# A change to a kernel

A Trainium2 kernel in Tile. Each change is traced through the code before it is run; then its result is given, and at the end why.

## The inputs

From the reference program:

~~~python
D_MODEL = 1024
BATCH = 1
SEQ = 256
DEPTH = 1
CTX_LEN = 256
GRID_W = 64
F_GROUPS = 4
F_GROUP_DIM = 128
F_DIM = F_GROUPS * F_GROUP_DIM
NQK_HEADS = 4
NV_HEADS = 8
DK = 128
DV = 128
QK_DIM = NQK_HEADS * DK
V_DIM = NV_HEADS * DV
QKV_DIM = 2 * QK_DIM + V_DIM
CONV_K = 3
CHUNK = 64
BETA_OFF = QKV_DIM
A_OFF = BETA_OFF + 2 * NV_HEADS
GDN_IN_COLS = A_OFF + 2 * NV_HEADS
Z_OFF = GDN_IN_COLS
F_OFF = Z_OFF + V_DIM
GA_OFF = F_OFF + F_DIM
GB_OFF = GA_OFF + D_MODEL
IN_COLS = GB_OFF + D_MODEL
N_EXPERTS = 32
TOP_K = 4
D_EXPERT = D_MODEL
SWIGLU_ALPHA = 1.702
SWIGLU_LIMIT = 7.0
MOE_BLOCK = 128
EPS = 1e-6
kernel_name = 'hybrid_fnet_gdn_moe_dit_block'
_drawn_inputs = setup_inputs
def setup_inputs(seed: int = 0) -> dict:
    key = jax.random.key(seed)
    ks = jax.random.split(key, 32)
    D = D_MODEL
    nrm = lambda k, shape, s: jax.random.normal(k, shape, jnp.float32) * s
    dt = jnp.exp(jax.random.uniform(ks[11], (DEPTH, 2, NV_HEADS), jnp.float32, math.log(1e-3), math.log(1e-1)))
    return {
        'x': nrm(ks[0], (BATCH, SEQ, D), 1.0),
        'c': nrm(ks[1], (BATCH, D), 1.0),
        'ctx': nrm(ks[2], (BATCH, CTX_LEN, D), 1.0),
        'c_ctx': nrm(ks[3], (D,), 1.0),
        'w_mod': nrm(ks[4], (DEPTH, D, 6 * D), 0.5 * D ** -0.5),
        'b_mod': nrm(ks[5], (DEPTH, 6 * D), 0.02),
        'norm1_g': 1.0 + nrm(ks[6], (DEPTH, D), 0.05),
        'norm2_g': 1.0 + nrm(ks[7], (DEPTH, D), 0.05),
        'w_in': nrm(ks[8], (DEPTH, D, IN_COLS), D ** -0.5),
        'conv_w': nrm(ks[9], (DEPTH, CONV_K, CONV_K, QKV_DIM), 1.0 / CONV_K),
        'a_log': jnp.log(jax.random.uniform(ks[10], (DEPTH, 2, NV_HEADS), jnp.float32, 1.0, 16.0)),
        'dt_bias': dt + jnp.log(-jnp.expm1(-dt)),
        'gdn_norm_g': 1.0 + nrm(ks[12], (DEPTH, DV), 0.05),
        'w_fourier_out': nrm(ks[13], (DEPTH, F_DIM, D), F_DIM ** -0.5),
        'w_gdn_out': nrm(ks[14], (DEPTH, V_DIM, D), V_DIM ** -0.5),
        'w_merge_out': nrm(ks[15], (DEPTH, D, D), D ** -0.5),
        'w_router': nrm(ks[16], (DEPTH, D, N_EXPERTS), D ** -0.5),
        'b_router': nrm(ks[17], (DEPTH, N_EXPERTS), 0.01),
        'w_gate': nrm(ks[18], (DEPTH, N_EXPERTS, D, D_EXPERT), D ** -0.5),
        'b_gate': nrm(ks[19], (DEPTH, N_EXPERTS, D_EXPERT), 0.01),
        'w_up': nrm(ks[20], (DEPTH, N_EXPERTS, D, D_EXPERT), D ** -0.5),
        'b_up': nrm(ks[21], (DEPTH, N_EXPERTS, D_EXPERT), 0.01),
        'w_down': nrm(ks[22], (DEPTH, N_EXPERTS, D_EXPERT, D), D_EXPERT ** -0.5),
        'b_down': nrm(ks[23], (DEPTH, N_EXPERTS, D), 0.01),
        'final_norm_g': 1.0 + nrm(ks[24], (D,), 0.05),
    }
def setup_inputs(seed=0):
    import zlib
    import numpy as np
    out = dict(_drawn_inputs(seed))
    spreads = {}
    factors = {'ctx': 4.506,
     'c_ctx': 5.917,
     'norm1_g': 3.125,
     'gdn_norm_g': 6.589,
     'b_router': 40.194,
     'b_gate': 64.0,
     'b_up': 64.0,
     'b_down': 64.0,
     'norm2_g': 6.104}
    for name, (base, spread) in spreads.items():
        noise = np.random.default_rng([zlib.crc32(name.encode()), seed]).standard_normal(out[name].shape)
        drawn = base * np.exp(spread * noise) if base else spread * noise
        out[name] = __import__('jax').numpy.asarray(drawn.astype(out[name].dtype))
    for name, factor in factors.items():
        out[name] = (out[name] * factor).astype(out[name].dtype)
    return out
~~~

## The kernel

This version passes the check below. Parts that the changes do not touch are left out, as marked.

~~~python
from contextlib import ExitStack
import numpy as np
import concourse.bass as bass
import concourse.tile as tile
from concourse import mybir
from concourse._compat import with_exitstack
F32 = mybir.dt.float32
U32 = mybir.dt.uint32
AF = mybir.ActivationFunctionType
ALU = mybir.AluOpType
AX = mybir.AxisListType
PSUM = bass.MemoryType.PSUM
D = 1024
EPS = 1e-6
DK = 128
NE = 32
CAP = 64
NPG = 16
KOFF, QOFF, VOFF, BOFF, ZOFF, FOFF, GAOFF, GBOFF = 512, 0, 1024, 2048, 2080, 3104, 3616, 4640
_C = {}
_o = 0
for _n, _w in (("ident", 128), ("mle", 128), ("mge", 128), ("mgt", 128), ("mlt", 128), ("par0", 128), ("par1", 128),
               ("cgt", 64), ("clt", 64), ("cle", 64), ("cge", 64), ("sel", 32), ("before", 128), ("ones", 128),
               ("iota", 64), ("cl", 1024), ("cc", 128), ("sc", 128)):
    _C[_n] = (_o, _w)
    _o += _w
NCST = _o
NEARLY = _C["cl"][0]
def _constants():
    a = np.zeros((128, NCST), np.float32)
    def put(n, v):
        o, w = _C[n]
        a[:, o:o + w] = v
    t = np.arange(128)[:, None]
    i = np.arange(128)[None, :]
    same = (t // 64) == (i // 64)
    put("ident", t == i)
    put("mle", same & (t <= i))
    put("mge", same & (t >= i))
    put("mgt", same & (t > i))
    put("mlt", same & (t < i))
    put("par0", np.broadcast_to(t < 64, (128, 128)))
    put("par1", np.broadcast_to(t >= 64, (128, 128)))
    j = np.arange(64)[None, :]
    tl = t % 64
    put("cgt", tl > j)
    put("clt", tl < j)
    put("cle", tl <= j)
    put("cge", tl >= j)
    put("sel", (t % 32) == np.arange(32)[None, :])
    put("before", t < i)
    put("ones", 1.0)
    put("iota", np.broadcast_to(j, (128, 64)))
    pos = np.arange(256)
    ang = 2.0 * np.pi * ((pos[:, None] * pos[None, :]) % 256) / 256.0
    cs = np.concatenate([np.cos(ang), np.sin(ang)], axis=1) / 16.0
    put("cl", cs.reshape(2, 128, 512).transpose(1, 0, 2).reshape(128, 1024))
    ang = 2.0 * np.pi * ((t * i) % 128) / 128.0
    put("cc", np.cos(ang) / np.sqrt(128.0))
    put("sc", -np.sin(ang) / np.sqrt(128.0))
    return a
@with_exitstack
def hybrid_block(es: ExitStack, tc: tile.TileContext, cst, x, c, ctx, c_ctx, w_mod, b_mod, norm1_g, norm2_g, w_in,
                 conv_w, a_log, dt_bias, gdn_norm_g, w_fourier_out, w_gdn_out, w_merge_out, w_router, b_router,
                 w_gate, b_gate, w_up, b_up, w_down, b_down, final_norm_g, out, dbg=None, upto=99):
    nc = tc.nc
    V, A, G, PE, SP = nc.vector, nc.scalar, nc.gpsimd, nc.tensor, nc.sync
    mm = PE.matmul
    cp = es.enter_context(tc.tile_pool(name="cp", bufs=1))
    pg = es.enter_context(tc.tile_pool(name="pg", bufs=NPG))
    t1 = es.enter_context(ExitStack())
    tmp = t1.enter_context(tc.tile_pool(name="tmp", bufs=2))
    ps = t1.enter_context(tc.tile_pool(name="ps", bufs=1, space=PSUM))
    _nb = {"pj": 2, "tp": 2, "sc": 4}
    def P(tag):
        return ps.tile([128, 512], F32, name="ps_" + tag, tag=tag, bufs=_nb[tag])
    def T(tag, bufs=2, n=512):
        return tmp.tile([128, n], F32, name=tag, tag=tag, bufs=bufs)
    def page(name):
        return pg.tile([128, 2048], F32, name=name, tag="pg")
    def load(src, name, eng=None):
        t_ = page(name)
        n = src.shape[1]
        (eng or SP).dma_start(out=t_.rearrange("p (a b) -> p a b", a=n), in_=src)
        return t_.rearrange("p (a b) -> p a b", a=n)
    def kview(w):
        return w.rearrange("(k p) n -> p k n", p=128)
    x0_pg = load(x[0].rearrange("(t p) d -> p t d", p=128), "x0_pg")
    ctx_pg = load(ctx[0].rearrange("(t p) d -> p t d", p=128), "ctx_pg")
    rows_a = T("vT", 2)[:, 0:128]
    rows_b = T("vT", 2)[0:56, 0:128]
    cw_rows = conv_w[0].rearrange("a b (j p) -> (a b j) p", p=128)
    A.dma_start(out=rows_b[16:24, :], in_=c[0].rearrange("(k p) -> k p", p=128))
    A.dma_start(out=rows_b[24:32, :], in_=c_ctx.rearrange("(k p) -> k p", p=128))
    A.dma_start(out=rows_b[32:40, :], in_=norm1_g[0].rearrange("(k p) -> k p", p=128))
    A.dma_start(out=rows_b[40:56, :], in_=b_mod[0, 0:2048].rearrange("(k p) -> k p", p=128))
    A.dma_start(out=rows_b[0:16, :], in_=cw_rows[128:144])
    cs = cp.tile([128, NEARLY], F32, name="cs")
    A.dma_start(out=cs, in_=cst[:, 0:NEARLY])
    A.dma_start(out=rows_a, in_=cw_rows[0:128])
    wm = [load(w_mod[0, k * 128:(k + 1) * 128, 0:2048].rearrange("p (a n) -> p a n", a=4), "wm") for k in range(8)]
    def C(n):
        o, w = _C[n]
        return cs[:, o:o + w]
    ident = C("ident")
    alog_b = cp.tile([128, 16], F32, name="alog_b")
    dtb_b = cp.tile([128, 16], F32, name="dtb_b")
    gng_b = cp.tile([128, 128], F32, name="gng_b")
    A.dma_start(out=alog_b, in_=a_log.rearrange("l d h -> l (d h)").broadcast_to([128, 16]))
    A.dma_start(out=dtb_b, in_=dt_bias.rearrange("l d h -> l (d h)").broadcast_to([128, 16]))
    A.dma_start(out=gng_b, in_=gdn_norm_g.broadcast_to([128, 128]))
    wba = cp.tile([128, 8, 32], F32, name="wba")
    A.dma_start(out=wba, in_=kview(w_in[0])[:, :, BOFF:BOFF + 32])
    wr = cp.tile([128, 8, 32], F32, name="wr")
    A.dma_start(out=wr, in_=kview(w_router[0]))
    def win(off, name):
        return [load(kview(w_in[0])[:, 4 * i:4 * i + 4, off:off + 512], name) for i in range(2)]
    colv = cp.tile([128, 184], F32, name="colv")
    p = P("tp")
    PE.transpose(p[:, 128:184], rows_b, ident[:56, :56])
    PE.transpose(p[:, 0:128], rows_a, ident)
    V.tensor_copy(colv, p[:, 0:184])
    def cw(tap, j):
        o = tap * 16 + j
        return colv[:, o:o + 1]
    scT = cp.tile([128, 8, 32], F32, name="scT")
    V.memset(scT, 0.0)
    A.activation(scT[:, :, 0:2], colv[:, 144:160].rearrange("p (s k) -> p k s", s=2), AF.Silu)
    pm = P("sc")
    for k in range(8):
        for j in range(4):
            mm(pm[32 * j:32 * j + 32, :], scT[:, k, :], wm[k][:, j, :], start=(k == 0), stop=(k == 7))
    mrow = T("mg", 3)
    A.copy(mrow, pm)
    pt = P("tp")
    for q in range(4):
        PE.transpose(pt[:, q * 128:(q + 1) * 128], mrow[:, q * 128:(q + 1) * 128], ident)
    sh1 = cp.tile([128, 8, 2], F32, name="sh1")
    a1 = cp.tile([128, 8, 2], F32, name="a1")
    ptv = pt.rearrange("p (cc w jj m) -> p w jj cc m", cc=4, w=2, jj=2)
    for w, dst in ((0, sh1), (1, a1)):
        V.tensor_tensor(out=dst.rearrange("p (jj cc) s -> p jj cc s", jj=2), in0=ptv[:, w, :, :, 0:2],
                        in1=colv[:, 168 + 8 * w:176 + 8 * w].rearrange("p (jj cc s) -> p jj cc s", jj=2, s=1).broadcast_to([128, 2, 4, 2]),
                        op=ALU.add)
    V.scalar_tensor_tensor(out=a1, in0=a1, scalar=1.0, in1=colv[:, 160:168].rearrange("p (k s) -> p k s", s=1).broadcast_to([128, 8, 2]),
                           op0=ALU.add, op1=ALU.mult)
    mh = cp.tile([128, 16], F32, name="mh")
    V.memset(mh, -0.5)
    ss = cp.tile([128, 4], F32, name="ss")
# ... lines 150 to 154 left out
    rstd = cp.tile([128, 4], F32, name="rstd")
    V.tensor_scalar(ss, ss, 1.0 / D, EPS, op0=ALU.mult, op1=ALU.add)
    G.tensor_tensor(out=rstd, in0=ss, in1=mh[:, 0:4], op=ALU.pow)
    xn = [page("xnc").rearrange("p (t d) -> p t d", t=2), page("xnx").rearrange("p (t d) -> p t d", t=2)]
# ... lines 159 to 161 left out
    uT = [page("uT0").rearrange("p (k t) -> p k t", k=4), page("uT1").rearrange("p (k t) -> p k t", k=4)]
    def u(k):
        return uT[k // 4][:, k % 4, :]
    for k in range(8):
        p = P("tp")
        for s in range(2):
            for t in range(2):
                PE.transpose(p[:, (2 * s + t) * 128:(2 * s + t + 1) * 128], xn[s][:, t, k * 128:(k + 1) * 128], ident)
        for s in range(2):
            m = 1 - s
            if k % 2 == 0:
                A.activation(u(k)[:, 256 * s:256 * s + 256], p[:, 256 * s:256 * s + 256], AF.Identity,
                             bias=sh1[:, k, m:m + 1], scale=a1[:, k, m:m + 1])
            else:
                V.tensor_scalar(u(k)[:, 256 * s:256 * s + 256], p[:, 256 * s:256 * s + 256], a1[:, k, m:m + 1],
                                sh1[:, k, m:m + 1], op0=ALU.mult, op1=ALU.add)
    if dbg:
        dbg("uT0", uT[0]); dbg("uT1", uT[1])
    if upto <= 1:
        return
    p = P("sc")
    for k in range(8):
        j = k % 4
        mm(p[32 * j:32 * j + 32, :], wba[:, k, :], u(k), start=(k < 4), stop=(k >= 4))
    bap = T("mg", 3)
    A.copy(bap, p)
    p = P("sc")
    for t in range(4):
        mm(p[:, t * 32:(t + 1) * 32], bap[:, t * 128:(t + 1) * 128], C("sel"), start=True, stop=True)
    ba = cp.tile([128, 4, 32], F32, name="ba")
    V.tensor_copy(ba, p[:, 0:128].rearrange("p (t n) -> p t n", t=4))
    def sm(name, *shape):
        return cp.tile([128, *shape], F32, name=name)
# ... lines 195 to 199 left out
    zz = sm("zz", 4, 16)
    V.tensor_tensor(out=zz, in0=ba[:, :, 16:32], in1=dtb_b.rearrange("p (o n) -> p o n", o=1).broadcast_to([128, 4, 16]), op=ALU.add)
    e1 = sm("e1", 4, 16)
    A.activation(e1, zz, AF.Abs)
    A.activation(e1, e1, AF.Exp, scale=-1.0)
# ... lines 205 to 207 left out
    A.activation(lnw, w1, AF.Ln)
    V.scalar_tensor_tensor(out=e1, in0=w1, scalar=-1.0, in1=e1, op0=ALU.add, op1=ALU.subtract)
    V.reciprocal(w1, w1)
    V.tensor_mul(e1, e1, w1)
    V.tensor_sub(lnw, lnw, e1)
    V.scalar_tensor_tensor(out=zz, in0=zz, scalar=0.0, in1=lnw, op0=ALU.max, op1=ALU.add)
    nea = sm("nea", 16)
    A.activation(nea, alog_b, AF.Exp)
    lg = sm("lg", 4, 16)
    V.scalar_tensor_tensor(out=lg, in0=zz, scalar=-1.0, in1=nea.rearrange("p (o n) -> p o n", o=1).broadcast_to([128, 4, 16]),
                           op0=ALU.mult, op1=ALU.mult)
    p = P("sc")
    for d in range(2):
        r = lg[:, :, 8 * d:8 * d + 8]
        mm(p[:, 32 * d:32 * d + 32], C("mle" if d == 0 else "mge"), r, start=True, stop=True)
        mm(p[:, 64 + 32 * d:96 + 32 * d], C("mgt" if d == 0 else "mlt"), r, start=True, stop=True)
        mm(p[:, 128 + 64 * d:192 + 64 * d], C("par0" if d == 0 else "par1"), lg, start=True, stop=True)
    ex = sm("ex", 256)
    A.activation(ex, p[:, 0:256], AF.Exp)
    egc = ex[:, 0:64].rearrange("p (d t h) -> p d t h", d=2, t=4)
    erest = ex[:, 64:128].rearrange("p (d t h) -> p d t h", d=2, t=4)
    ege = ex[:, 128:256].rearrange("p (q t n) -> p q t n", q=2, t=4)
    def conv(raw, has_ctx, j, dst):
        w_ = 512 if has_ctx else 256
        o = 256 if has_ctx else 0
        acc = T("acc", 3)
        A.activation(acc[:, :w_], raw[:, :w_], AF.Copy, scale=cw(4, j))
        def tap(ov, iv, wap):
            V.scalar_tensor_tensor(out=ov, in0=iv, scalar=wap, in1=ov, op0=ALU.mult, op1=ALU.add)
        if has_ctx:
            tap(acc[:, 1:256], raw[:, 0:255], cw(3, j))
# ... lines 239 to 241 left out
        for dr in (-1, 0, 1):
            for dc in (-1, 0, 1):
                if dr == 0 and dc == 0:
                    continue
                r0, r1 = max(0, -dr), min(4, 4 - dr)
# ... lines 247 to 251 left out
    for h in range(4):
        p = P("pj")
        for k in range(8):
            mm(p, wk[k // 4][:, k % 4, h * 128:(h + 1) * 128], u(k), start=(k == 0), stop=(k == 7))
        conv(p, True, 4 + h, kT[:, h, :])
    ktok = page("ktok").rearrange("p (t n) -> p t n", t=4)
    ssk = sm("ssk", 16)
    for t in range(4):
        p = P("tp")
        for h in range(4):
            PE.transpose(p[:, h * 128:(h + 1) * 128], kT[:, h, t * 128:(t + 1) * 128], ident)
        A.copy(ktok[:, t, :], p)
        sq = T("bv", 2, 1024)[:, 0:512]
        G.tensor_tensor(out=sq, in0=ktok[:, t, :], in1=ktok[:, t, :], op=ALU.mult)
        V.tensor_reduce(out=ssk[:, 4 * t:4 * t + 4], in_=sq.rearrange("p (h n) -> p h n", h=4), axis=AX.X, op=ALU.add)
# ... lines 267 to 274 left out
        V.tensor_tensor(out=bn[:, d].rearrange("p t (h o) -> p t h o", o=2),
                        in0=beta[:, :, 8 * d:8 * d + 8].rearrange("p t (h o) -> p t h o", o=2), in1=nkb, op=ALU.mult)
        V.tensor_tensor(out=bn2[:, d].rearrange("p t (h o) -> p t h o", o=2),
                        in0=bn[:, d].rearrange("p t (h o) -> p t h o", o=2), in1=nkb, op=ALU.mult)
    V.scalar_tensor_tensor(out=cf, in0=bn2, scalar=-1.0, in1=egc, op0=ALU.mult, op1=ALU.mult)
# ... lines 280 to 288 left out
    if dbg:
        dbg("kT", kT); dbg("lg", lg); dbg("beta", beta); dbg("nk", nk); dbg("ex", ex); dbg("mix", mix)
    def bc3(ap, a, b):
        return ap.rearrange("p (o n) -> p o n", o=1).broadcast_to([128, a, b])
    kkm = page("kkm").rearrange("p (d m n) -> p d m n", d=2, n=64)
    for t2 in range(2):
# ... lines 295 to 301 left out
        for d in range(2):
            V.tensor_tensor(out=kkm[:, d, 8 * t2:8 * t2 + 8, :], in0=p.rearrange("p (m n) -> p m n", n=64),
                            in1=bc3(C("cgt" if d == 0 else "clt"), 8, 64), op=ALU.mult)
    def decay(t, d, lhs, col):
        r = T("rr", 2)
        G.tensor_tensor(out=r.rearrange("p (h n) -> p h n", h=8),
                        in0=lg[:, t, 8 * d:8 * d + 8].rearrange("p (h o) -> p h o", o=1).broadcast_to([128, 8, 64]),
                        in1=bc3(C(col), 8, 64), op=ALU.mult)
        e = P("sc")
        mm(e, C(lhs), r, start=True, stop=True)
        dd = T("ye", 2)
        A.activation(dd, e, AF.Exp)
        return dd.rearrange("p (g o n) -> p g o n", g=4, o=2)
# ... lines 315 to 353 left out
        V.tensor_tensor(out=qm.rearrange("p (m n) -> p m n", n=64), in0=p.rearrange("p (m n) -> p m n", n=64),
                        in1=bc3(C("cle" if d == 0 else "cge"), 8, 64), op=ALU.mult)
# ... lines 356 to 451 left out
    A.dma_start(out=dft, in_=cst[:, NEARLY:NCST])
# ... lines 453 to 471 left out
    S = None
    for s in range(2):
        for n in range(4):
# ... lines 475 to 478 left out
            R = [slice(64 * hf[d], 64 * hf[d] + 64) for d in range(2)]
# ... lines 480 to 484 left out
            Sn = None if last else tmp.tile([128, 2, 1024], F32, name="S", tag="S", bufs=2)
            for g in range(2):
# ... lines 487 to 512 left out
                if not last:
                    for d in range(2):
# ... lines 515 to 519 left out
                        if first:
                            A.copy(Sn[:, d, 512 * g:512 * g + 512], p)
                        else:
                            for hl in range(4):
                                h = 4 * g + hl
                                V.scalar_tensor_tensor(out=Sn[:, d, h * 128:h * 128 + 128], in0=S[:, d, h * 128:h * 128 + 128],
                                                       scalar=ege[:, hf[d], ti[d], 8 * d + h:8 * d + h + 1], in1=p[:, hl * 128:hl * 128 + 128],
                                                       op0=ALU.mult, op1=ALU.add)
                if s == 1:
                    p = P("sc")
                    for hl in range(4):
                        h = 4 * g + hl
                        for d in range(2):
                            mm(p[R[d], hl * 128:hl * 128 + 128], qk[R[d], d, ch[d] // 2, h, :], ysb[R[d], hl * 128:hl * 128 + 128], start=True, stop=True)
                    isb = T("isb", 2)
                    A.copy(isb, p)
                    p = P("sc")
                    for kl in range(2):
                        kh = 2 * g + kl
                        for d in range(2):
                            o = (ti[d] - 2) * 128 + 64 * hf[d]
                            mm(p[R[d], 256 * kl:256 * kl + 256], qT[:, kh, o:o + 64], S[:, d, kh * 256:kh * 256 + 256], start=True, stop=True)
                    for hl in range(4):
                        h = 4 * g + hl
                        V.scalar_tensor_tensor(out=o_st[n // 2][:, n % 2, h * 128:h * 128 + 128], in0=p[:, hl * 128:hl * 128 + 128],
                                               scalar=mix[:, 3, st, h:h + 1], in1=isb[:, hl * 128:hl * 128 + 128], op0=ALU.mult, op1=ALU.add)
            S = Sn
            if dbg and st == 3:
                dbg("S4", S)
    if upto <= 5:
        return
    gab = [page("gab0").rearrange("p (j t) -> p j t", j=4), page("gab1").rearrange("p (j t) -> p j t", j=4)]
    for g in range(2):
        wga = win(GAOFF + 512 * g, "wga")
        wgb = win(GBOFF + 512 * g, "wgb")
        for j in range(4):
            p = P("pj")
            for b, w in enumerate((wga, wgb)):
                for k in range(8):
                    mm(p[:, 256 * b:256 * b + 256], w[k // 4][:, k % 4, j * 128:(j + 1) * 128], u(k)[:, 256:512], start=(k == 0), stop=(k == 7))
            A.activation(gab[g][:, j, :], p, AF.Sigmoid)
    mrow2 = []
    for b in range(2):
# ... lines 563 to 566 left out
        A.dma_start(out=br[0:128:32, :], in_=b_mod[0, o:o + 2048].rearrange("(j n) -> j n", j=4))
# ... lines 568 to 571 left out
        mr = T("isb", 2)
        V.tensor_tensor(out=mr, in0=pm, in1=br, op=ALU.add)
        mrow2.append(mr)
    mod_a = page("mod_a").rearrange("p (a n) -> p a n", a=2)
# ... lines 576 to 580 left out
    n2b = T("bv", 2, 1024)
    A.dma_start(out=n2b, in_=norm2_g.broadcast_to([128, 1024]))
    V.scalar_tensor_tensor(out=a2b, in0=a2b, scalar=1.0, in1=n2b, op0=ALU.add, op1=ALU.mult)
    if dbg:
        dbg("mod_a", mod_a); dbg("mod_b", mod_b)
    oo = page("oo").rearrange("p (t v) -> p t v", t=2)
    ms = sm("ms", 2, 8)
    for t in range(2):
        for hh in range(2):
            r = slice(64 * hh, 64 * hh + 64)
            nf, nb = 2 * t + hh, 3 - 2 * t - hh
            V.tensor_tensor(out=oo[r, t, :], in0=o_st[nf // 2][r, nf % 2, :], in1=o_st[nb // 2][r, nb % 2, :], op=ALU.add)
        for h in range(8):
            junk = T("bv", 2, 1024)
            A.activation(junk[:, 0:128], oo[:, t, h * 128:(h + 1) * 128], AF.Square, accum_out=ms[:, t, h:h + 1])
    V.scalar_tensor_tensor(out=ms.rearrange("p t (h o) -> p (t h) o", o=2), in0=ms.rearrange("p t (h o) -> p (t h) o", o=2), scalar=1.0 / DK,
                           in1=epsn.rearrange("p t (h o) -> p (t h) o", o=1).broadcast_to([128, 8, 2]), op0=ALU.mult, op1=ALU.add)
    G.tensor_tensor(out=ms.rearrange("p t h -> p (t h)"), in0=ms.rearrange("p t h -> p (t h)"), in1=mh, op=ALU.pow)
    if dbg:
        dbg("oo", oo)
    ybT = page("ybT").rearrange("p (k t) -> p k t", k=8)
    for t in range(2):
# ... lines 603 to 605 left out
        for hq in range(2):
            p = P("tp")
            for hl in range(4):
                h = 4 * hq + hl
                PE.transpose(p[:, hl * 128:(hl + 1) * 128], oo[:, t, h * 128:(h + 1) * 128], ident)
            A.copy(ybT[:, 4 * hq:4 * hq + 4, t * 128:(t + 1) * 128], p.rearrange("p (k n) -> p k n", k=4))
    wfo = [load(kview(w_fourier_out[0])[:, 2 * i:2 * i + 2, :], "wfo") for i in range(2)]
    wgo = [load(kview(w_gdn_out[0])[:, 2 * i:2 * i + 2, :], "wgo") for i in range(4)]
    mT = page("mT").rearrange("p (k t) -> p k t", k=8)
    for j in range(8):
# ... lines 616 to 621 left out
        V.tensor_tensor(out=mg, in0=p, in1=gab[j // 4][:, j % 4, :], op=ALU.mult)
        G.tensor_tensor(out=mT[:, j, :], in0=mg[:, 0:256], in1=mg[:, 256:512], op=ALU.add)
    wmo = [load(kview(w_merge_out[0])[:, 2 * i:2 * i + 2, :], "wmo") for i in range(4)]
    x_pg = load(x[0].rearrange("(t p) d -> p t d", p=128), "x_pg")
    ss2 = sm("ss2", 2)
    for t in range(2):
        for g in range(2):
# ... lines 629 to 632 left out
            V.tensor_tensor(out=mg, in0=p, in1=g1b[:, 512 * g:512 * g + 512], op=ALU.mult)
            V.tensor_tensor(out=x_pg[:, t, 512 * g:512 * g + 512], in0=x_pg[:, t, 512 * g:512 * g + 512], in1=mg, op=ALU.add)
    if dbg:
        dbg("x1", x_pg)
    h2 = page("h2").rearrange("p (t d) -> p t d", t=2)
    for t in range(2):
        junk = T("bv", 2, 1024)
        A.activation(junk, x_pg[:, t, :], AF.Square, accum_out=ss2[:, t:t + 1])
        V.tensor_scalar(ss2[:, t:t + 1], ss2[:, t:t + 1], 1.0 / D, EPS, op0=ALU.mult, op1=ALU.add)
        G.tensor_tensor(out=ss2[:, t:t + 1], in0=ss2[:, t:t + 1], in1=mh[:, 0:1], op=ALU.pow)
        V.scalar_tensor_tensor(out=h2[:, t, :], in0=x_pg[:, t, :], scalar=ss2[:, t:t + 1], in1=a2b, op0=ALU.mult, op1=ALU.mult)
        V.tensor_tensor(out=h2[:, t, :], in0=h2[:, t, :], in1=sh2b, op=ALU.add)
    h2T = page("h2T").rearrange("p (k t) -> p k t", k=8)
    for t in range(2):
        for kq in range(2):
            p = P("tp")
            for kl in range(4):
                PE.transpose(p[:, kl * 128:(kl + 1) * 128], h2[:, t, (4 * kq + kl) * 128:(4 * kq + kl + 1) * 128], ident)
            A.copy(h2T[:, 4 * kq:4 * kq + 4, t * 128:(t + 1) * 128], p.rearrange("p (k n) -> p k n", k=4))
    p = P("sc")
    for k in range(8):
        j = k % 4
        mm(p[32 * j:32 * j + 32, 0:256], wr[:, k, :], h2T[:, k, :], start=(k < 4), stop=(k >= 4))
    lp = T("mg", 3)
    A.copy(lp[:, 0:256], p[:, 0:256])
    p = P("sc")
    for t in range(2):
        mm(p[:, t * 32:(t + 1) * 32], lp[:, t * 128:(t + 1) * 128], C("sel"), start=True, stop=True)
    brb = sm("brb", 32)
    A.dma_start(out=brb, in_=b_router.broadcast_to([128, 32]))
    lo = sm("lo", 2, 32)
    V.tensor_tensor(out=lo, in0=p[:, 0:64].rearrange("p (t n) -> p t n", t=2), in1=bc3(brb, 2, 32), op=ALU.add)
    m8 = sm("m8", 2, 8)
    ix = cp.tile([128, 2, 8], U32, name="ix")
    ixf = sm("ixf", 2, 8)
    et = sm("et", 2, 4)
    sw = sm("sw", 2)
    msk = sm("msk", 2, 32)
    wt = sm("wt", 2, 32)
    nmx = sm("nmx", 2)
    hot = sm("hot", 4, 32)
    hw = sm("hw", 4, 32)
    iota = C("iota")
    for t in range(2):
        V.max(m8[:, t, :], lo[:, t, :])
        V.max_index(ix[:, t, :], m8[:, t, :], lo[:, t, :])
        V.tensor_copy(ixf[:, t, :], ix[:, t, :])
        V.tensor_scalar_mul(nmx[:, t:t + 1], m8[:, t, 0:1], -1.0)
        A.activation(et[:, t, :], m8[:, t, 0:4], AF.Exp, bias=nmx[:, t:t + 1], accum_out=sw[:, t:t + 1])
        V.reciprocal(sw[:, t:t + 1], sw[:, t:t + 1])
        V.tensor_scalar_mul(et[:, t, :], et[:, t, :], sw[:, t:t + 1])
        V.tensor_tensor(out=hot, in0=bc3(iota[:, 0:32], 4, 32), in1=ixf[:, t, 0:4].rearrange("p (h o) -> p h o", o=1).broadcast_to([128, 4, 32]),
                        op=ALU.is_equal)
        V.tensor_tensor(out=hw, in0=hot, in1=et[:, t, :].rearrange("p (h o) -> p h o", o=1).broadcast_to([128, 4, 32]), op=ALU.mult)
        V.tensor_reduce(out=msk[:, t, :], in_=hot.rearrange("p q e -> p e q"), axis=AX.X, op=ALU.add)
        V.tensor_reduce(out=wt[:, t, :], in_=hw.rearrange("p q e -> p e q"), axis=AX.X, op=ALU.add)
    p = P("sc")
    mm(p[:, 0:32], C("before"), msk[:, 0, :], start=True, stop=True)
    mm(p[:, 32:64], C("before"), msk[:, 1, :], start=True, stop=False)
    mm(p[:, 32:64], C("ones"), msk[:, 0, :], start=False, stop=True)
    posm = sm("posm", 2, 32)
    V.scalar_tensor_tensor(out=posm, in0=p[:, 0:64].rearrange("p (t n) -> p t n", t=2), scalar=1.0, in1=msk, op0=ALU.add, op1=ALU.mult)
    V.tensor_scalar_add(posm, posm, -1.0)
    if dbg:
        dbg("h2", h2); dbg("lo", lo); dbg("wt", wt); dbg("posm", posm)
    if upto <= 6:
        return
    t1.close()
    tmp = es.enter_context(tc.tile_pool(name="tmp2", bufs=2, reuse_waits="tile"))
    ps2 = es.enter_context(tc.tile_pool(name="ps2", bufs=1, space=PSUM, reuse_waits="tile"))
    _nb2 = {"gu": 3, "dn": 1, "tp": 2, "st": 2}
    def Q(tag):
        return ps2.tile([128, 512], F32, name="ps_" + tag, tag=tag, bufs=_nb2[tag])
    bias = tmp.tile([96, 1024], F32, name="bias", bufs=1)
    A.dma_start(out=bias[0:32, :], in_=b_gate[0])
    A.dma_start(out=bias[32:64, :], in_=b_up[0])
    A.dma_start(out=bias[64:96, :], in_=b_down[0])
    fng = tmp.tile([128, 1024], F32, name="fng", bufs=1)
    A.dma_start(out=fng, in_=final_norm_g.rearrange("(o n) -> o n", o=1).broadcast_to([128, 1024]))
    acc = page("acc").rearrange("p (t d) -> p t d", t=2)
    wpad = T("oh", 2)
    V.memset(wpad, 0.0)
    wpv = wpad.rearrange("p (t n) -> p t n", n=128)
    for t in range(2):
        V.tensor_copy(wpv[:, t, 64:96], wt[:, t, :])
    p = Q("tp")
    for t in range(2):
        PE.transpose(p[:, t * 128:(t + 1) * 128], wpv[:, t, :], ident)
    wT0 = T("ow", 2)
    A.copy(wT0[:, 0:256], p[:, 0:256])
    for t in range(2):
        for g in range(2):
            p = Q("st")
            mm(p, wT0[64:96, t * 128:(t + 1) * 128], bias[64:96, 512 * g:512 * g + 512], start=True, stop=True)
            V.tensor_copy(acc[:, t, 512 * g:512 * g + 512], p)
    def prep(j):
        oh = T("oh", 2)
        ohv = oh[:, 0:256].rearrange("p (t e n) -> p t e n", t=2, e=2)
        V.tensor_tensor(out=ohv, in0=iota.rearrange("p (a b n) -> p a b n", a=1, b=1).broadcast_to([128, 2, 2, 64]),
                        in1=posm[:, :, 2 * j:2 * j + 2].rearrange("p t (e o) -> p t e o", o=1).broadcast_to([128, 2, 2, 64]), op=ALU.is_equal)
        ow = T("ow", 2)
        owv = ow[:, 0:512].rearrange("p (t e b n) -> p t e b n", t=2, e=2, b=2)
        for b in range(2):
            G.tensor_tensor(out=owv[:, :, :, b, :], in0=ohv,
                            in1=wt[:, :, 2 * j:2 * j + 2].rearrange("p t (e o) -> p t e o", o=1).broadcast_to([128, 2, 2, 64]), op=ALU.mult)
        xg = T("xg", 2, 1024).rearrange("p (k n) -> p k n", k=8)
        for kq in range(2):
            p = Q("tp")
            for kl in range(4):
                k = 4 * kq + kl
                for t in range(2):
                    mm(p[:, kl * 128:(kl + 1) * 128], h2[:, t, k * 128:(k + 1) * 128], oh[:, 128 * t:128 * t + 128], start=(t == 0), stop=(t == 1))
            A.copy(xg[:, 4 * kq:4 * kq + 4, :], p.rearrange("p (k n) -> p k n", k=4))
        wT = T("wT", 2).rearrange("p (e n) -> p e n", e=2)
        p = Q("tp")
        for e in range(2):
            for t in range(2):
                PE.transpose(p[:, (2 * e + t) * 128:(2 * e + t + 1) * 128], ow[:, 256 * t + 128 * e:256 * t + 128 * e + 128], ident)
        A.copy(wT, p.rearrange("p (e n) -> p e n", e=2))
        return xg, wT
    def wload(w, e, name):
        return [load(kview(w[0, e])[:, 2 * i:2 * i + 2, :], name) for i in range(4)]
    def gate_up(e, xg):
        el = e % 2
        wg = wload(w_gate, e, "wg")
        wu = wload(w_up, e, "wu")
        pp = []
        for b, w in enumerate((wg, wu)):
            p = Q("gu")
            oneh = ident[32 * b:32 * b + 32, 32 * b + e:32 * b + e + 1].broadcast_to([32, 64])
            for g in range(2):
                mm(p[64 * g:64 * g + 64, :], oneh, bias[32 * b:32 * b + 32, 512 * g:512 * g + 512], start=True, stop=False)
            for k in range(8):
                for g in range(2):
                    mm(p[64 * g:64 * g + 64, :], xg[:, k, 64 * el:64 * el + 64], w[k // 2][:, k % 2, 512 * g:512 * g + 512],
                       start=False, stop=(k == 7))
            pp.append(p)
        gt = T("gt", 2)
        V.tensor_scalar_min(gt, pp[0], 7.0)
        sg = T("sg", 2)
        A.activation(sg, gt, AF.Sigmoid, scale=1.702)
        up = T("up", 2)
        V.tensor_scalar(up, pp[1], 7.0, -7.0, op0=ALU.min, op1=ALU.max)
        V.scalar_tensor_tensor(out=up, in0=up, scalar=1.0, in1=gt, op0=ALU.add, op1=ALU.mult)
        G.tensor_tensor(out=up, in0=up, in1=sg, op=ALU.mult)
        p = Q("tp")
        for q in range(4):
            PE.transpose(p[:, q * 128:(q + 1) * 128], up[:, q * 128:(q + 1) * 128], ident)
        aT = T("aT", 2).rearrange("p (q n) -> p q n", q=4)
        A.copy(aT, p.rearrange("p (q n) -> p q n", q=4))
        return aT
    def down(e, aT, wT):
        wd = wload(w_down, e, "wd")
        p = Q("dn")
        for f in range(8):
            for g in range(2):
                mm(p[64 * g:64 * g + 64, :], aT[:, f % 4, 64 * (f // 4):64 * (f // 4) + 64], wd[f // 2][:, f % 2, 512 * g:512 * g + 512],
                   start=(f == 0), stop=(f == 7))
        ys = T("ys", 2)
        A.copy(ys, p)
        for g in range(2):
            for t in range(2):
                p = Q("st")
                mm(p, wT[64 * g:64 * g + 64, e % 2, t * 128:(t + 1) * 128], ys[64 * g:64 * g + 64, :], start=True, stop=True)
                V.tensor_tensor(out=acc[:, t, 512 * g:512 * g + 512], in0=acc[:, t, 512 * g:512 * g + 512], in1=p, op=ALU.add)
    cur = prep(0)
    for e in range(NE):
        if e % 2 == 0 and e > 0:
            cur = nxt
        aT = gate_up(e, cur[0])
        if e % 2 == 1 and e + 1 < NE:
            nxt = prep((e + 1) // 2)
        down(e, aT, cur[1])
    ssf = sm("ssf", 2)
    for t in range(2):
        V.tensor_tensor(out=acc[:, t, :], in0=acc[:, t, :], in1=g2b, op=ALU.mult)
        V.tensor_tensor(out=acc[:, t, :], in0=acc[:, t, :], in1=x_pg[:, t, :], op=ALU.add)
        junk = T("xg", 2, 1024)
        A.activation(junk, acc[:, t, :], AF.Square, accum_out=ssf[:, t:t + 1])
        V.tensor_scalar(ssf[:, t:t + 1], ssf[:, t:t + 1], 1.0 / D, EPS, op0=ALU.mult, op1=ALU.add)
        G.tensor_tensor(out=ssf[:, t:t + 1], in0=ssf[:, t:t + 1], in1=mh[:, 0:1], op=ALU.pow)
        V.scalar_tensor_tensor(out=acc[:, t, :], in0=acc[:, t, :], scalar=ssf[:, t:t + 1], in1=fng, op0=ALU.mult, op1=ALU.mult)
        SP.dma_start(out=out[0, t * 128:(t + 1) * 128, :], in_=acc[:, t, :])
_INS = ['x', 'c', 'ctx', 'c_ctx', 'w_mod', 'b_mod', 'norm1_g', 'norm2_g', 'w_in', 'conv_w', 'a_log', 'dt_bias', 'gdn_norm_g',
        'w_fourier_out', 'w_gdn_out', 'w_merge_out', 'w_router', 'b_router', 'w_gate', 'b_gate', 'w_up', 'b_up', 'w_down', 'b_down',
        'final_norm_g']
_OUTS = [((1, 256, 1024), 'float32')]
def kernel(**inputs):
    import numpy as _np
    import concourse.bacc as _bacc
    import concourse.tile as _tile
    from concourse import mybir as _mybir
    from concourse.bass_utils import run_bass_kernel_spmd as _run
    nc = _bacc.Bacc("TRN2", target_bir_lowering=False, num_devices=1)
    arrays, args = {}, []
    for name in ['cst'] + _INS:
        a = _np.ascontiguousarray(_constants() if name == 'cst' else inputs[name])
        arrays[f"in_{name}_dram"] = a
        args.append(nc.dram_tensor(f"in_{name}_dram", a.shape, _mybir.dt.from_np(a.dtype), kind="ExternalInput").ap())
    for i, (shape, dtype) in enumerate(_OUTS):
        dt = _mybir.dt.from_np(_np.dtype(dtype))
        args.append(nc.dram_tensor(f"out_{i}_dram", shape, dt, kind="ExternalOutput").ap())
    with _tile.TileContext(nc) as tc:
        hybrid_block(tc, *args)
    r = _run(nc, [arrays], core_ids=[0])
    got = tuple(r.results[0][f"out_{i}_dram"] for i in range(len(_OUTS)))
    return got[0]
~~~

## The check

Each version is built for the chip and then run in the instruction-level simulator with its race detector on. The run must end, and the outputs must be finite and agree with the reference within bounds. A version can fail by a data race, a semaphore race, a deadlock, NaN or inf, wrong values, a read of memory that it has not written, or a refusal by the build. The simulator fills memory that was never written with NaN and refuses most reads of bytes that still belong to an earlier tile. Tile gives a tile its slot at its first write; tiles of one tag take their slots in the order in which the code first writes them, while other ready work may be reordered; a deadlock over slots is found when the kernel is built. The race detector takes semaphore waits and drains, with what follows from them, as order. Queue order serves between TensorE's matmuls and transposes, except in the row-tile case below; on another engine it does not order a compute instruction's write after an earlier compute instruction's read, whatever the distance. It also counts as data races, when nothing orders them, two engines on one PSUM bank and 32-partition quadrant, reads included; two matmuls from different row tiles of one tiling mode into one bank and quadrant; and two Pool instructions in which different Q7 cores both read or both write the same 16 partitions, the cores being counted from each operand's start partition. A wait on an engine's compute instruction covers its earlier compute instructions. Most reads of SBUF or PSUM bytes last written under another tensor's name are refused, padding included.

## Change 1, to the kernel above

~~~diff
--- before.py
+++ after.py
@@ -6,6 +6,7 @@
 from concourse._compat import with_exitstack
 F32 = mybir.dt.float32
 U32 = mybir.dt.uint32
+I32 = mybir.dt.int32
 AF = mybir.ActivationFunctionType
 ALU = mybir.AluOpType
 AX = mybir.AxisListType
@@ -15,13 +16,15 @@
 DK = 128
 NE = 32
 CAP = 64
+NOV = 15
+OVAT = 15
 NPG = 16
 KOFF, QOFF, VOFF, BOFF, ZOFF, FOFF, GAOFF, GBOFF = 512, 0, 1024, 2048, 2080, 3104, 3616, 4640
 _C = {}
 _o = 0
 for _n, _w in (("ident", 128), ("mle", 128), ("mge", 128), ("mgt", 128), ("mlt", 128), ("par0", 128), ("par1", 128),
                ("cgt", 64), ("clt", 64), ("cle", 64), ("cge", 64), ("sel", 32), ("before", 128), ("ones", 128),
-               ("iota", 64), ("cl", 1024), ("cc", 128), ("sc", 128)):
+               ("iota", 64), ("pid", 1), ("cl", 1024), ("cc", 128), ("sc", 128)):
     _C[_n] = (_o, _w)
     _o += _w
 NCST = _o
@@ -51,6 +54,7 @@
     put("before", t < i)
     put("ones", 1.0)
     put("iota", np.broadcast_to(j, (128, 64)))
+    put("pid", t % 32)
     pos = np.arange(256)
     ang = 2.0 * np.pi * ((pos[:, None] * pos[None, :]) % 256) / 256.0
     cs = np.concatenate([np.cos(ang), np.sin(ang)], axis=1) / 16.0
@@ -725,47 +729,81 @@
             p = Q("st")
             mm(p, wT0[64:96, t * 128:(t + 1) * 128], bias[64:96, 512 * g:512 * g + 512], start=True, stop=True)
             V.tensor_copy(acc[:, t, 512 * g:512 * g + 512], p)
-    def prep(j):
+    p = Q("tp")
+    mm(p[0:32, 0:128], msk[:, 0, :], C("ones"), start=True, stop=False)
+    mm(p[0:32, 0:128], msk[:, 1, :], C("ones"), start=False, stop=True)
+    nvT = T("oh", 2)[0:32, 0:128]
+    V.tensor_single_scalar(nvT, p[0:32, 0:128], CAP + 0.5, ALU.is_gt)
+    for b in range(2, 256 // CAP):
+        V.scalar_tensor_tensor(out=nvT, in0=p[0:32, 0:128], scalar=CAP * b + 0.5, in1=nvT, op0=ALU.is_gt, op1=ALU.add)
+    p = Q("tp")
+    mm(p[:, 0:32], nvT, C("before")[0:32, 0:32], start=True, stop=True)
+    mm(p[:, 32:64], nvT, ident[0:32, 0:32], start=True, stop=True)
+    mm(p[:, 64:65], nvT, C("ones")[0:32, 0:1], start=True, stop=True)
+    nv = sm("nv", 65)
+    V.tensor_copy(nv, p[:, 0:65])
+    nov_i = cp.tile([128, 1], I32, name="nov_i")
+    V.tensor_copy(nov_i, nv[:, 64:65])
+    sel = T("gt", 2)[:, 0:NOV * 32].rearrange("p (i e) -> p i e", e=32)
+    sb_ = T("sg", 2)[:, 0:NOV * 32].rearrange("p (i e) -> p i e", e=32)
+    it_b = iota[:, 0:NOV].rearrange("p (i o) -> p i o", o=1).broadcast_to([128, NOV, 32])
+    V.tensor_tensor(out=sb_, in0=it_b, in1=bc3(nv[:, 0:32], NOV, 32), op=ALU.subtract)
+    V.tensor_tensor(out=sel, in0=sb_, in1=bc3(nv[:, 32:64], NOV, 32), op=ALU.is_lt)
+    V.scalar_tensor_tensor(out=sel, in0=sb_, scalar=0.0, in1=sel, op0=ALU.is_ge, op1=ALU.mult)
+    ov_b, ov_e = sm("ov_b", NOV), sm("ov_e", NOV)
+    V.scalar_tensor_tensor(out=sb_, in0=sb_, scalar=1.0, in1=sel, op0=ALU.add, op1=ALU.mult)
+    V.tensor_reduce(out=ov_b, in_=sb_, axis=AX.X, op=ALU.add)
+    V.tensor_tensor(out=sb_, in0=sel, in1=bc3(iota[:, 0:32], NOV, 32), op=ALU.mult)
+    V.tensor_reduce(out=ov_e, in_=sb_, axis=AX.X, op=ALU.add)
+    ov_ei = cp.tile([128, NOV], I32, name="ov_ei")
+    V.tensor_copy(ov_ei, ov_e)
+    ov_h, ov_p, ov_w = sm("ov_h", NOV), sm("ov_p", NOV, 2), sm("ov_w", NOV, 2)
+    V.tensor_scalar(ov_h, ov_e, C("pid"), None, op0=ALU.is_equal)
+    for t in range(2):
+        V.tensor_tensor(out=sb_, in0=sel, in1=bc3(posm[:, t, :], NOV, 32), op=ALU.mult)
+        V.tensor_reduce(out=ov_p[:, :, t], in_=sb_, axis=AX.X, op=ALU.add)
+        V.scalar_tensor_tensor(out=ov_p[:, :, t], in0=ov_b, scalar=-float(CAP), in1=ov_p[:, :, t], op0=ALU.mult, op1=ALU.add)
+        V.tensor_tensor(out=sb_, in0=sel, in1=bc3(wt[:, t, :], NOV, 32), op=ALU.mult)
+        V.tensor_reduce(out=ov_w[:, :, t], in_=sb_, axis=AX.X, op=ALU.add)
+    def prep(pos, wgt, ne):
+        n = 64 * ne
         oh = T("oh", 2)
-        ohv = oh[:, 0:256].rearrange("p (t e n) -> p t e n", t=2, e=2)
-        V.tensor_tensor(out=ohv, in0=iota.rearrange("p (a b n) -> p a b n", a=1, b=1).broadcast_to([128, 2, 2, 64]),
-                        in1=posm[:, :, 2 * j:2 * j + 2].rearrange("p t (e o) -> p t e o", o=1).broadcast_to([128, 2, 2, 64]), op=ALU.is_equal)
+        ohv = oh[:, 0:2 * n].rearrange("p (t e n) -> p t e n", t=2, e=ne)
+        V.tensor_tensor(out=ohv, in0=iota.rearrange("p (a b n) -> p a b n", a=1, b=1).broadcast_to([128, 2, ne, 64]),
+                        in1=pos.rearrange("p t (e o) -> p t e o", o=1).broadcast_to([128, 2, ne, 64]), op=ALU.is_equal)
         ow = T("ow", 2)
-        owv = ow[:, 0:512].rearrange("p (t e b n) -> p t e b n", t=2, e=2, b=2)
+        owv = ow[:, 0:4 * n].rearrange("p (t e b n) -> p t e b n", t=2, e=ne, b=2)
         for b in range(2):
             G.tensor_tensor(out=owv[:, :, :, b, :], in0=ohv,
-                            in1=wt[:, :, 2 * j:2 * j + 2].rearrange("p t (e o) -> p t e o", o=1).broadcast_to([128, 2, 2, 64]), op=ALU.mult)
-        xg = T("xg", 2, 1024).rearrange("p (k n) -> p k n", k=8)
+                            in1=wgt.rearrange("p t (e o) -> p t e o", o=1).broadcast_to([128, 2, ne, 64]), op=ALU.mult)
+        xg = T("xg", 2, 1024)[:, 0:8 * n].rearrange("p (k n) -> p k n", k=8)
         for kq in range(2):
             p = Q("tp")
             for kl in range(4):
                 k = 4 * kq + kl
                 for t in range(2):
-                    mm(p[:, kl * 128:(kl + 1) * 128], h2[:, t, k * 128:(k + 1) * 128], oh[:, 128 * t:128 * t + 128], start=(t == 0), stop=(t == 1))
-            A.copy(xg[:, 4 * kq:4 * kq + 4, :], p.rearrange("p (k n) -> p k n", k=4))
-        wT = T("wT", 2).rearrange("p (e n) -> p e n", e=2)
+                    mm(p[:, kl * n:(kl + 1) * n], h2[:, t, k * 128:(k + 1) * 128], oh[:, n * t:n * t + n], start=(t == 0), stop=(t == 1))
+            A.copy(xg[:, 4 * kq:4 * kq + 4, :], p[:, 0:4 * n].rearrange("p (k n) -> p k n", k=4))
+        wT = T("wT", 2)[:, 0:256 * ne].rearrange("p (e n) -> p e n", e=ne)
         p = Q("tp")
-        for e in range(2):
+        for e in range(ne):
             for t in range(2):
-                PE.transpose(p[:, (2 * e + t) * 128:(2 * e + t + 1) * 128], ow[:, 256 * t + 128 * e:256 * t + 128 * e + 128], ident)
-        A.copy(wT, p.rearrange("p (e n) -> p e n", e=2))
+                PE.transpose(p[:, (2 * e + t) * 128:(2 * e + t + 1) * 128], ow[:, 2 * n * t + 128 * e:2 * n * t + 128 * e + 128], ident)
+        A.copy(wT, p[:, 0:256 * ne].rearrange("p (e n) -> p e n", e=ne))
         return xg, wT
     def wload(w, e, name):
         return [load(kview(w[0, e])[:, 2 * i:2 * i + 2, :], name) for i in range(4)]
-    def gate_up(e, xg):
-        el = e % 2
-        wg = wload(w_gate, e, "wg")
-        wu = wload(w_up, e, "wu")
+    def gate_up(wgu, xg, oneh):
         pp = []
-        for b, w in enumerate((wg, wu)):
+        for b in range(2):
             p = Q("gu")
-            oneh = ident[32 * b:32 * b + 32, 32 * b + e:32 * b + e + 1].broadcast_to([32, 64])
+            r = slice(32 * b, 32 * b + 32)
             for g in range(2):
-                mm(p[64 * g:64 * g + 64, :], oneh, bias[32 * b:32 * b + 32, 512 * g:512 * g + 512], start=True, stop=False)
+                mm(p[64 * g:64 * g + 64, :], oneh[b], bias[r, 512 * g:512 * g + 512], start=True, stop=False)
             for k in range(8):
+                w = wgu(b, k)
                 for g in range(2):
-                    mm(p[64 * g:64 * g + 64, :], xg[:, k, 64 * el:64 * el + 64], w[k // 2][:, k % 2, 512 * g:512 * g + 512],
-                       start=False, stop=(k == 7))
+                    mm(p[64 * g:64 * g + 64, :], xg[:, k, :], w[:, 512 * g:512 * g + 512], start=False, stop=(k == 7))
             pp.append(p)
         gt = T("gt", 2)
         V.tensor_scalar_min(gt, pp[0], 7.0)
@@ -781,28 +819,54 @@
         aT = T("aT", 2).rearrange("p (q n) -> p q n", q=4)
         A.copy(aT, p.rearrange("p (q n) -> p q n", q=4))
         return aT
-    def down(e, aT, wT):
-        wd = wload(w_down, e, "wd")
+    def down(wd, aT, wT):
         p = Q("dn")
         for f in range(8):
+            w = wd(f)
             for g in range(2):
-                mm(p[64 * g:64 * g + 64, :], aT[:, f % 4, 64 * (f // 4):64 * (f // 4) + 64], wd[f // 2][:, f % 2, 512 * g:512 * g + 512],
+                mm(p[64 * g:64 * g + 64, :], aT[:, f % 4, 64 * (f // 4):64 * (f // 4) + 64], w[:, 512 * g:512 * g + 512],
                    start=(f == 0), stop=(f == 7))
         ys = T("ys", 2)
         A.copy(ys, p)
         for g in range(2):
             for t in range(2):
                 p = Q("st")
-                mm(p, wT[64 * g:64 * g + 64, e % 2, t * 128:(t + 1) * 128], ys[64 * g:64 * g + 64, :], start=True, stop=True)
+                mm(p, wT[64 * g:64 * g + 64, t * 128:(t + 1) * 128], ys[64 * g:64 * g + 64, :], start=True, stop=True)
                 V.tensor_tensor(out=acc[:, t, 512 * g:512 * g + 512], in0=acc[:, t, 512 * g:512 * g + 512], in1=p, op=ALU.add)
-    cur = prep(0)
+    def further_blocks():
+        n_ov = nc.values_load(nov_i[0:1, 0:1], min_val=0, max_val=NOV)
+        with tc.For_i(0, n_ov) as i:
+            e = nc.values_load(ov_ei[0:1, bass.ds(i, 1)], engines=[mybir.EngineType.SP], min_val=0, max_val=NE - 1)
+            cur_ = T("cur", 1, 5)
+            V.tensor_copy(cur_[:, 0:2], ov_p[:, bass.ds(i, 1), :].rearrange("p o t -> p (o t)"))
+            V.tensor_copy(cur_[:, 2:4], ov_w[:, bass.ds(i, 1), :].rearrange("p o t -> p (o t)"))
+            V.tensor_copy(cur_[:, 4:5], ov_h[:, bass.ds(i, 1)])
+            def wchunk(w, k):
+                t_ = T("xg", 2, 1024)
+                SP.dma_start(out=t_, in_=w[0, bass.ds(e, 1), k * 128:(k + 1) * 128, :].rearrange("o p n -> p (o n)"))
+                return t_
+            xg, wT = prep(cur_[:, 0:2].rearrange("p (t e) -> p t e", e=1), cur_[:, 2:4].rearrange("p (t e) -> p t e", e=1), 1)
+            oneh = [cur_[32 * b:32 * b + 32, 4:5].broadcast_to([32, 64]) for b in range(2)]
+            xs = T("wT", 2).rearrange("p (k n) -> p k n", k=8)
+            V.tensor_copy(xs, xg)
+            aT = gate_up(lambda b, k: wchunk((w_gate, w_up)[b], k), xs, oneh)
+            down(lambda f: wchunk(w_down, f), aT, wT[:, 0, :])
+    def pair(j):
+        return prep(posm[:, :, 2 * j:2 * j + 2], wt[:, :, 2 * j:2 * j + 2], 2)
+    nxt = pair(0)
     for e in range(NE):
-        if e % 2 == 0 and e > 0:
+        if e % 2 == 0:
             cur = nxt
-        aT = gate_up(e, cur[0])
-        if e % 2 == 1 and e + 1 < NE:
-            nxt = prep((e + 1) // 2)
-        down(e, aT, cur[1])
+        wgu = [wload(w_gate, e, "wg"), wload(w_up, e, "wu")]
+        wd = wload(w_down, e, "wd")
+        el = e % 2
+        oneh = [ident[32 * b:32 * b + 32, 32 * b + e:32 * b + e + 1].broadcast_to([32, 64]) for b in range(2)]
+        aT = gate_up(lambda b, k: wgu[b][k // 2][:, k % 2, :], cur[0][:, :, 64 * el:64 * el + 64], oneh)
+        if el == 1 and e + 1 < NE:
+            nxt = pair((e + 1) // 2)
+        down(lambda f: wd[f // 2][:, f % 2, :], aT, cur[1][:, el, :])
+        if e == OVAT:
+            further_blocks()
     ssf = sm("ssf", 2)
     for t in range(2):
         V.tensor_tensor(out=acc[:, t, :], in0=acc[:, t, :], in1=g2b, op=ALU.mult)
~~~

### Trace

1. The diff, hunk by hunk.
- `I32`, `NOV = 15`, `OVAT = 15` are added.
- Constant `pid` (one column, `t % 32`) goes before `cl`, so `NEARLY` becomes 1505 and tile `cs` grows by 4 bytes per partition.
- An expert load count is added: `nvT` (tag `oh`), two `tp` banks, `nv`, `nov_i`, `sel` (tag `gt`), `sb_` (tag `sg`), `ov_b`, `ov_e`, `ov_ei`, `ov_h`, `ov_p`, `ov_w` (pool `cp`).
- `prep` takes `pos`, `wgt`, `ne`; tags `oh`, `ow`, `xg`, `wT`, PSUM tag `tp`.
- `gate_up` and `down` take weight callables; `wd` pages are requested before `gate_up`.
- `further_blocks` adds a runtime loop with tags `cur`, `oh`, `ow`, `xg`, `wT`, `gt`, `sg`, `up`, `aT`, `ys`.
- The main loop calls `further_blocks()` after `down` when `e == 15`.

2. Constants. The columns up to `iota` add to 896 + 256 + 32 + 256 + 64 = 1504, and `pid` makes 1505. `cs` is loaded by `cst[:, 0:NEARLY]`, which covers `pid`. `dft` is loaded from `cst[:, NEARLY:NCST]`; the lines that slice it are left out, so nothing is claimed about them.

3. The count. `mm(p[0:32, 0:128], msk[:, 0, :], C("ones"), ...)` has K = 128, M = 32, N = 128 and accumulates two token halves. Row e holds expert e's count in every column. With `CAP` 64, the first compare gives 1 above 64.5, and `range(2, 4)` adds one each above 128.5 and 192.5. That is the number of further blocks. VectorE reads one PSUM input per instruction here, since `in1=nvT` is in SBUF. All 32 rows that are read are written.

4. The next `tp` bank. `nvT` as stationary is 32 rows by 128 columns, moving operands start at partition 0, and outputs are columns 0:32, 32:64 and 64:65. Each group is a single start-and-stop matmul, so the second clearing of bits loses nothing already written. `before[t, i] = t < i` gives the exclusive prefix. `V.tensor_copy(nv, p[:, 0:65])` reads exactly those columns.

5. Block table. `sel` and `sb_` are 15 × 32 = 480 of 512 floats. `sb_` is i minus prefix, and `sel` is 1 where 0 <= `sb_` < count. `ov_b` becomes (index within expert) + 1, so positions 64 to 127 map to 0 to 63 for the first further block. Can 15 rows be too few? 256 tokens × 4 picks = 1024 assignments; a further block appears for each filled 64 before it, and 1024 / 64 = 16. Sixteen would need counts strictly above each multiple of 64, so the total stays at 15 or below. The number closes it.

6. Are untouched positions harmful? An unpicked token has `posm` = -1, which becomes -65 or lower and never equals `iota`. A token with position outside the block misses 0..63 as well. Unused rows are not visited, because the loop ends at `n_ov`.

7. Pages. Each expert now asks for 4 + 4 + 4 = 12 pages before `gate_up`. Held beside them are `acc`, `h2`, `x_pg` and the page with `g2b`, which makes 16 if the latter is a single page. Would a further live page block it? The last `wd` pages would wait for the first `wg` page, whose reader in `gate_up` needs only `wg`/`wu` pages written earlier. No cycle there.

8. Widths in `prep`. For `ne=2`, n is 128 and the old shapes return. For `ne=1`, n is 64: `oh` uses 128 columns, `ow` 256, `xg` 512, `wT` 256. The transpose slices start at 128t and are 128 wide, inside 256. Both `b` copies fill each one.

9. `gate_up` in the runtime loop. `oneh[1]` is `cur_[32:64, 4:5]`, matched with `bias[32:64]`, so start partitions agree. `ov_h` is 1 where `t % 32` equals the expert, so the right bias row is chosen. `down` receives `wT[:, 0, :]`, two-dimensional, as its slice expects.

10. Slots of tag `xg` (2 bufs) at the loop. In trip `e = 15`, `el == 1` and `e + 1 < NE`, so `nxt = pair(8)` runs before `down` and before `further_blocks()`. Pair 8's `xg` is read by `gate_up` of experts 16 and 17, after the loop, so it holds one slot throughout. The loop's `prep` takes the other one, left by pair 7. `V.tensor_copy(xs, xg)` is meant to free that one, and then the weight chunks would rotate through it one at a time. This tag would work, provided `xs` can be written.

11. Slots of tag `wT` (2 bufs). By hand:
- pair 7's `wT`: slot A, last read by `down` at e = 15.
- pair 8's `wT`: slot B, written before the loop in code order, read by `down` at e = 16 and e = 17.
- loop `wT` from `prep(..., 1)`: slot A, once pair 7's reads end. It is read by the loop's `down`, after the loop's `gate_up`.
- `xs = T("wT", 2)`: a third tile of the tag while both slots are held.

12. Can either slot come free for `xs`? Slot A needs the loop's `down`, which takes `aT` from `gate_up`, which reads `xs`. Slot B needs `down` at e = 16 and 17, which follow the loop in code and lie outside its body. Could pair 8's `wT` be written later instead? Tiles of one tag are first written in code order, and `pair(8)` stands before the loop, so no. Three tiles must be live in two slots, and `xs` waits on its own successors. The wait exists even on the first trip and does not depend on `n_ov`, as the body is scheduled once.

13. Other tags in the loop. Pair 8's `oh` and `ow` end with `prep`'s matmuls and transposes, so they free themselves. `gt`, `sg`, `up`, `aT` and `ys` hold only finished tiles of e = 15. The PSUM tags `tp`, `gu`, `dn` and `st` have no tile that outlives its copy.

14. Operands and space. `values_load` reads int32 tiles `nov_i` and `ov_ei`, both written by VectorE first. Dynamic slices of width 1 lie in the free dimension. The DMA chunk is [128, 1024] from the DRAM tensor. New `cp` bytes are well under 2 KiB. No illegal operand shows in the printed lines.

15. Weighing. The arithmetic of the further blocks appears sound, and no race or unwritten read was found. The `wT` cycle of steps 11 and 12 is certain on every schedule and is met when the kernel is built, before any value is computed. The forecast is a deadlock over slots; the remaining doubt is an earlier refusal of a runtime index form.

Verdict before the run: it deadlocks (chance of passing: 4 in 100).

### Result

The version deadlocked.

~~~text
DeadlockException: Deadlock detected!
Tile xg_5010 (needed by I-4979, BassTileLoopBlock from kernel.py::838) is waiting for a slot of tag 'xg' (without tag= or offset=, a tile's tag is its name) of pool 'tmp2' (bufs=2); only 1 of that tag's slots is held (by xg_4906), but this control-flow block can't start until as many are free as its body uses.
Tile wg_5278 (needed by I-5279, InstDMACopy from kernel.py::88) is waiting for a slot of tag 'pg' of pool 'pg' (bufs=16); all of that tag's slots are held by acc_2876, h2_2767, mod_b_2474, wd_5186, wd_5188, wd_5190, wd_5192, wg_5170, wg_5172, wg_5174, wg_5176, wu_5178, wu_5180, wu_5182, wu_5184, x_pg_2716.
If the tiles on a line above must be live at the same time, raise bufs= for their tag or give some of them another tag.
  line 899, in kernel: with _tile.TileContext(nc) as tc:
~~~

## Trying a fix

The loop block must start with as many `xg` slots free as its body uses. The body uses both: `prep` writes one tile and `wchunk` rotates the weight chunks through the tag. `xg_4906` is pair 8's tile: in trip 15 `nxt = pair((e + 1) // 2)` precedes `further_blocks()`, and its readers are experts 16 and 17 after the loop. Step 10 let that tag pass; steps 11 and 12 name pair 8's other held tile, in `wT`, where the body also needs both slots. The line set off is the added `further_blocks()` behind the prefetch. The `wg_5278` line is expert 17's page request behind expert 16's twelve pages, a consequence. With two buffers a tag and the body's tags as they are, the repair must leave both tags empty at the loop. Writing the next pair after it cures both without new buffers.

~~~diff
--- before.py
+++ after.py
@@ -863,9 +863,9 @@
         oneh = [ident[32 * b:32 * b + 32, 32 * b + e:32 * b + e + 1].broadcast_to([32, 64]) for b in range(2)]
         aT = gate_up(lambda b, k: wgu[b][k // 2][:, k % 2, :], cur[0][:, :, 64 * el:64 * el + 64], oneh)
-        if el == 1 and e + 1 < NE:
-            nxt = pair((e + 1) // 2)
         down(lambda f: wd[f // 2][:, f % 2, :], aT, cur[1][:, el, :])
         if e == OVAT:
             further_blocks()
+        if el == 1 and e + 1 < NE:
+            nxt = pair((e + 1) // 2)
     ssf = sm("ssf", 2)
     for t in range(2):
~~~

Pair 7's tiles end with `down` of expert 15, so the loop finds both `xg` and both `wT` slots free. Inside, `wT` and `xs` fill two slots, and chunks reuse the `xg` slot that the copy to `xs` frees. Pair 8 comes after the loop but before expert 16 reads it. No space is added and the loop takes no pages. The remaining risk is a fault the build never reached: a runtime index, register load or race inside the loop. Chance of passing: 83 in 100.

The patched version passed the check.

The build and the check accept the order loop first, next pair after it, so the fault is cured; the patched version was not run on a chip. All 15 later `pair` calls now stand behind `down`, although only pair 8 had to move. Its preparation can no longer come before the loop. No run tested the `wT` clash apart from the `xg` one. The change's further blocks stay whole.

## Why change 1 failed

The deciding rule comes from the message: a control-flow block waits until, in each tag, as many slots are free as the tiles first written in its body use, so where those tiles use all of a tag's slots, a tile that must outlive the block takes away a slot that rotation inside the body cannot make up for. Before the change the same two-buffer prefetch was safe, because no control-flow block claimed slots as a whole; each tile waited only for its own slot.

On a chip. The build stops while the instructions are being ordered, so no program exists and nothing reaches a chip.

The trace in hindsight. The outcome was forecast rightly, but from another tag than the one that the message reports. Step 10 rightly found that pair 8's `xg` "holds one slot throughout", then is false in "This tag would work": chunks rotating through one slot do not help. Step 15 rests the forecast on "The `wT` cycle", while the message names `xg` for the loop and never `wT`.

Steps 11 and 12 hold by the printed code: three live tiles for two slots. The run did not show that second fault; the patched version lacks it, since pair 8's `wT` is first written after the loop. Step 7's open page count is settled at 16, with `mod_b` as the fourth page.

To carry over. When a runtime loop is placed where a prefetched tile is still to be read after it, count for each tag the slots held across the loop plus all the slots that the tiles first written in its body use: the block starts only when the latter are free, even if those tiles could rotate through fewer.
